# A change to a kernel

A Trainium2 kernel in raw Bass. Each change is traced through the code before it is run; then its result is given, and at the end why.

## The inputs

From the reference program:

~~~python
D_MODEL = 1024
BATCH = 1
SEQ = 256
DEPTH = 2
HEAD_DIM = 64
ATTN_WIDTH = D_MODEL // 2
ATTN_HEADS = ATTN_WIDTH // HEAD_DIM
KV_HEADS = 2
GROUP = ATTN_HEADS // KV_HEADS
IDX_HEADS = 16
IDX_DIM = 64
INDEX_TOPK = 256
Q_BLOCK = 128
CONV_WIDTH = D_MODEL // 4
CONV_KERNEL = 31
POOL_WIDTH = D_MODEL // 4
POOL_GROUPS = 4
POOL_GROUP_DIM = POOL_WIDTH // POOL_GROUPS
POOL_WINDOWS = (2, 4, 8, 16)
POOL_PAD = max(POOL_WINDOWS)
MIX_WIDTH = ATTN_WIDTH + CONV_WIDTH + POOL_WIDTH
D_FF = 4 * D_MODEL
PLE_DIM = 256
ROPE_THETA = 500000.0
ROPE_DIM = HEAD_DIM // 4
MAX_POS_OFFSET = 1024
NORM_EPS = 1e-6
LN_EPS = 1e-5
IN_SIZES = (
    ATTN_WIDTH,
    KV_HEADS * HEAD_DIM,
    KV_HEADS * HEAD_DIM,
    IDX_HEADS * IDX_DIM,
    IDX_DIM,
    IDX_HEADS,
    2 * CONV_WIDTH,
    POOL_WIDTH,
)
IN_WIDTH = int(sum(IN_SIZES))
IN_SPLITS = [int(v) for v in np.cumsum(IN_SIZES)[:-1]]
CHUNK = 64
EPS = 1e-6
LRU_WIDTH = D_MODEL
LRU_BLOCKS = 16
LRU_CONV = 4
LRU_C = 8.0
def setup_inputs(seed=0):
    out = dict(first_inputs(seed))
    for name, value in second_inputs(seed + 1).items():
        if name != "x":
            out[name + "_2"] = value
    return out
def setup_inputs(seed=0):
    import zlib
    import numpy as np
    out = dict(_drawn_inputs(seed))
    spreads = {}
    factors = {'conv_ln_b': 3.102,
     'ffn1_pre_g_2': 5.729,
     'ffn1_post_g_2': 8.0,
     'mix_pre_g_2': 2.745,
     'lru_conv_b_2': 5.661,
     'lru_b_a_2': 64.0,
     'lru_b_x_2': 64.0,
     'mix_post_g_2': 5.007,
     'ffn2_pre_g_2': 7.332,
     'ffn2_post_g_2': 26.484}
    for name, (base, spread) in spreads.items():
        noise = np.random.default_rng([zlib.crc32(name.encode()), seed]).standard_normal(out[name].shape)
        drawn = base * np.exp(spread * noise) if base else spread * noise
        out[name] = __import__('jax').numpy.asarray(drawn.astype(out[name].dtype))
    for name, factor in factors.items():
        out[name] = (out[name] * factor).astype(out[name].dtype)
    return out
~~~

## The kernel

This version passes the check below. Parts that the changes do not touch are left out, as marked.

~~~python
import math
from collections import Counter
import numpy as np
P = 128
S = 256
D = 1024
KT = D // P
LAYERS = 2
RING = 4
RAW = 4
CHUNK = 2048
SCRATCH = 1024
HALF = CHUNK // 2
# ... lines 14 to 17 left out
LN_EPS = 1e-5
TAPS = 31
TOPK = 64
# ... lines 21 to 34 stand in the diff
OFF = -1.0e30
UP1, DOWN1 = FFN1 // 256, FFN1 // 256
# ... lines 37 to 69 left out
def places():
    last, came, got = [-1] * RAW, [0] * RAW, []
    for s in range(TOTAL):
        slot = min(range(RAW // 2 if lent(s) else RAW), key=lambda n: last[n])
        came[slot] += 1
        got.append((slot, came[slot], last[slot]))
        last[slot] = s
# ... lines 77 to 83 stand in the diff
    def __init__(self, sem):
        self.sem, self.n = sem, 0
# ... lines 86 to 88 left out
    def do(self, ins, count=None, by=1):
        count = count or self.own
        ins.then_inc(count.sem, by)
        count.n += by
        self.latest = count
        return count.n
    def settle(self):
        if self.latest is not None:
            self.eng.wait_ge(self.latest.sem, self.latest.n)
class Bank:
    def __init__(self):
        self.free = None
    def take(self, pe, sem, value):
        if self.free is not None:
            pe.wait_ge(*self.free)
        self.free = (sem, value)
def build(nc, a, out):
# ... lines 106 to 109 left out
    ACT, ALU, AX = mybir.ActivationFunctionType, mybir.AluOpType, mybir.AxisListType
    with ExitStack() as ctx:
        place = [SCRATCH + 256]
        def sb(name, units, dtype=f32, at=None, shape=None):
            shape = shape or [P, units, S]
            if at is None:
                at = place[0]
                place[0] += -(-int(np.prod(shape[1:])) * 4 // 32) * 32
                assert place[0] <= 229344, (name, place[0])
            assert at + int(np.prod(shape[1:])) * 4 <= 229344, name
            return nc.alloc_sbuf_tensor_at(name, shape, dtype, offset=at)
        UNIT = S * 4
        raw_at = place[0]
        raw = sb("raw", 0, shape=[P, RAW, CHUNK])
        whi = sb("whi", 0, f32r, shape=[P, RING, CHUNK])
        wlo = sb("wlo", 0, f32r, shape=[P, RING, CHUNK])
# ... lines 126 to 130 left out
        bhi, blo = bhl[:, 0, :, :], bhl[:, 1, :, :]
        def unit(n):
            return R0 + n * UNIT
        FH = sb("FH", 0, at=unit(48), shape=[P, 4, 512])
        gain = sb("gain", 0, shape=[P, 2, D])
        cst_at = place[0]
# ... lines 137 to 143 stand in the diff
        vy = sb("vy", 0, shape=[P, 2])
        vh = sb("vh", 0, shape=[P, 2])
        vo = sb("vo", 0, shape=[P, 2])
# ... lines 147 to 154 stand in the diff
        free_at = place[0]
# ... lines 156 to 163 stand in the diff
        posi = sb("posi", 0, i32, shape=[P, S])
# ... lines 165 to 173 left out
        ZB = sb("ZB", 0, at=unit(4), shape=[P, 2, 512])
        KK = sb("KK", 2, at=unit(8))
# ... lines 176 to 189 stand in the diff
        PO = sb("PO", 2, at=unit(52))
# ... lines 191 to 197 stand in the diff
                                        enumerate(("ang", "turns", "posf", "ysin", "ycos")))
# ... lines 199 to 214 left out
        SCC = sb("SCC", 2, at=unit(11))
        XN2 = sb("XN2", 0, at=unit(22), shape=[P, D])
# ... lines 217 to 228 stand in the diff
        sem = {n: ctx.enter_context(nc.semaphore(n)) for n in names}
        def two(t, u):
            return t[:, u:u + 2, :].rearrange("p a n -> p (a n)")
        def wide(t, u=0, n=8):
            return t[:, u:u + n, :].rearrange("p a n -> p (a n)")
# ... lines 234 to 241 left out
        def cols(t):
            return slice(t * P, (t + 1) * P)
        def s1(L, name, j=0):
            return L * B1["end"] + B1[name] + j
        def s2(L, name, j=0):
# ... lines 247 to 251 left out
            def nxt(name, by=1):
                seen[name] += by
                eng.wait_ge(sem[name], seen[name])
            nxt.seen = seen
            return nxt
        with nc.Block() as block:
            @block.sync
            def _(sp):
                done = Counter()
                def load(s, parts=(0, 1)):
                    slot, _, before = PLACES[s]
# ... lines 263 to 265 left out
                            sp.wait_ge(sem["w_lo"], 2 * before + k + 1)
# ... lines 267 to 269 left out
                def load_taps(L, first, end):
                    for n in range(first, end):
                        k = PIECES * L + n
                        if n >= TAP_RING:
                            sp.wait_ge(sem["tap_used"], k - TAP_RING + 1)
                        sp.dma_start(tapw[n % TAP_RING][:, :, :].rearrange("p a n -> p (a n)"),
                                     a["taps"][k * P:(k + 1) * P, :]).then_inc(sem[f"tap_in{n % TAP_RING}"], 16)
                def load_par1(L):
                    sp.dma_start(par1[:, :], a["par1"][L * P:(L + 1) * P, :]).then_inc(sem["par_in"], 16)
# ... lines 279 to 292 left out
                for L in range(LAYERS):
                    for s in range(s1(L, "inp"), s1(L, "end")):
# ... lines 295 to 307 left out
                        if s == s1(L, "inp", 10):
                            if L:
                                sp.wait_ge(sem["split_free"], s1(L - 1, "ple") + 1)
                            load_taps(L, 0, 1)
                        if s == s1(L, "out", 2):
# ... lines 313 to 319 stand in the diff
                            sp.wait_ge(sem["h_ready"], 12 * L + 4)
                            load_gain(0, 4 * L + 3)
                        if s == s1(L, "ffn", 20) and L + 1 < LAYERS:
                            sp.wait_ge(sem["prod_ready"], 4 * L + 4)
                            sp.wait_ge(sem["p_ready"], L + 1)
                            load_par1(L + 1)
                for L in range(LAYERS):
                    for s in range(s2(L, "f1first"), s2(L, "f1first") + B2["end"]):
# ... lines 328 to 330 left out
                        if s == s2(L, "f1up", 9):
                            if L:
                                sp.wait_ge(sem["par_free"], L)
                            sp.wait_ge(sem["split_free"], s1(LAYERS - 1, "ple") + 1)
                            sp.dma_start(par2[:, 0:P2["end"]], a["par2"][L * P:(L + 1) * P, :]).then_inc(sem["par_in"], 16)
# ... lines 336 to 358 left out
            @block.gpsimd
# ... lines 360 to 366 stand in the diff
                    settle()
                    do(pool.tensor_tensor(r[:, t:t + 1], v[:, t:t + 1], half[:, 0:1], ALU.pow), counts[ready])
                def post(t, eps=EPS):
                    root(ssy, vy, ry, t, "ssy", "ry", eps)
                def pre(t):
# ... lines 372 to 381 stand in the diff
                for L in range(LAYERS):
                    if L:
                        pool.wait_ge(sem["split_free"], s1(L - 1, "ple") + 1)
                    do(pool.memset(YC[:, :, 0:SHIFTS - 1], 0.0))
                    do(pool.memset(W2[:, :, :], 0.0))
                    do(pool.memset(W4[:, :, :], 0.0))
# ... lines 388 to 393 stand in the diff
                    settle()
                    do(pool.tensor_tensor(W4[:, :, 3:end], W2[:, :, 3:end], W2[:, :, 1:end - 2], ALU.add))
# ... lines 396 to 404 left out
                                                  rc[lo_p:lo_p + 64, :], ALU.mult))
# ... lines 406 to 412 stand in the diff
                    for t in range(2):
# ... lines 414 to 416 left out
                for L in range(LAYERS):
                    if L == 0:
                        pool.wait_ge(sem["split_free"], s1(LAYERS - 1, "ple") + 1)
# ... lines 420 to 423 left out
                    for hd in range(RET_HEADS):
# ... lines 425 to 431 stand in the diff
                    for t in range(2):
# ... lines 433 to 436 left out
            def _(act):
# ... lines 438 to 444 stand in the diff
                    while at[0] <= 2 * min(upto, TOTAL - 1) + half_:
                        n = at[0]
                        s, k = divmod(n, 2)
                        if s >= RING and k == 0:
                            act.wait_ge(sem["split_free"], s - RING + 1)
                        c = slice(k * HALF, (k + 1) * HALF)
                        slot, came, _ = PLACES[s]
                        act.wait_ge(sem[f"w_in{2 * slot + k}"], 16 * came)
                        do(act.activation(whi[:, s % RING, c], raw[:, slot, c], ACT.Copy), counts["w_hi"])
                        at[0] += 1
                def used(s):
                    act.wait_ge(sem["split_free"], s + 1)
                def sq_y(t, bank, last, junk, scale=1.0 / 32):
                    for fb in range(2):
# ... lines 459 to 463 left out
                        do(act.activation(junk[:, :], acc[:, bank(t, fb), :], ACT.Square, scale=scale,
                                          accum_out=ssy[:, t, fb:fb + 1]), counts["ssy"])
                def sq_h(t, junk, event="h_ready"):
                    for fb in range(2):
# ... lines 468 to 470 left out
                        do(act.activation(junk[:, :], H[:, t, fcol(fb)], ACT.Square, scale=1.0 / 32,
                                          accum_out=ssh[:, t, fb:fb + 1]), counts["ssh"])
# ... lines 473 to 505 left out
                for L in range(LAYERS):
                    s0 = s1(L, "inp")
                    def copy(x, t):
                        bank = ub[:, 2 * x + t, :] if x < 2 else acc[:, 2 * (x - 2) + t, :]
# ... lines 510 to 530 left out
                    def relus(first, end):
                        for hd in range(first, end):
                            act.wait_ge(sem["dots_done"], IDX_HEADS * L + hd + 1)
                            if hd >= 3:
                                act.wait_ge(sem["relu_used"], IDX_HEADS * L + hd - 2)
                            bank = (ub[:, 3, :], ub[:, 0, :], acc[:, 1, :])[hd % 3]
                            do(act.activation(sm[:, hd % 3, :], bank[:, 0:RSPAN], ACT.Relu),
                               counts["relu_ready"])
                    def sigmoid(t):
                        if t:
                            used(s0 + 9)
# ... lines 542 to 554 stand in the diff
                        copy(0, 1)
# ... lines 556 to 582 left out
                    prep(s0 + 12)
# ... lines 584 to 591 stand in the diff
                        act.wait_ge(sem["sm_ready"], 4 * L + p + 1)
                        for hh in (2 * p, 2 * p + 1):
                            for t, (c0, c1) in enumerate(((0, P), (P, RSPAN))):
                                do(act.activation(sm[:, hh % 4, c0:c1], sm[:, hh % 4, c0:c1], ACT.Exp,
                                                  bias=rmax[:, hh, t:t + 1], accum_out=rsum[:, hh, t:t + 1]),
                                   counts["exp_ready"] if hh % 2 and t else None)
                    def turned(p):
                        act.wait_ge(sem["pt_done"], 4 * L + p + 1)
                        if p >= 2:
                            act.wait_ge(sem["pv_done"], 8 * L + 2 * p - 2)
                        r = 2 * (p % 2)
                        do(act.activation(turned_w[:, r:r + 2, :], ub[:, 2:4, 0:RSPAN], ACT.Copy), counts["pt_ready"])
                    def attended(h):
                        act.wait_ge(sem["pv_done"], HEADS * L + 4 * h + 4)
                        do(act.activation(two(bhi, 2 * h), acc[:, 2 * h, :], ACT.Copy), counts["ah"])
                    exps(0)
# ... lines 608 to 635 stand in the diff
                        sines()
# ... lines 637 to 790 left out
                    act.wait_ge(sem["par_in"], 16 * (LAYERS + L + 1))
# ... lines 792 to 875 left out
            def _(dve):
                line = Line(dve, Count(sem["dve_own"]))
# ... lines 878 to 885 stand in the diff
                    while at[0] <= 2 * min(upto, TOTAL - 1) + half_:
                        s, k = divmod(at[0], 2)
                        c = slice(k * HALF, (k + 1) * HALF)
                        dve.wait_ge(sem["w_hi"], at[0] + 1)
# ... lines 890 to 895 stand in the diff
                    gains_seen[slot] += 1
                    dve.wait_ge(sem[f"g_in{slot}"], 16 * gains_seen[slot])
# ... lines 898 to 948 left out
                    do(dve.tensor_scalar(yc, pf, -1.0, math.pi / 2, ALU.mult, ALU.add), counts["sin_in"])
# ... lines 950 to 976 left out
                for L in range(LAYERS):
# ... lines 978 to 983 left out
                    def rope(x):
# ... lines 985 to 990 left out
                        dve.wait_ge(sem["za"], 8 * L + ((3 if L else 2), 4, 6, 8)[x])
# ... lines 992 to 998 left out
                        do(dve.tensor_tensor(z4[:, :, :, 0:16], a4, b4, ALU.add), counts["zr"])
                    def index_sums(first, end):
                        for hd in range(first, end):
                            nxt("relu_ready")
                            settle()
                            for t, (c0, c1) in enumerate(((0, P), (P, RSPAN))):
                                do(dve.scalar_tensor_tensor(iacc[:, c0:c1], sm[:, hd % 3, c0:c1],
                                                            wi[:, t, hd:hd + 1], iacc[:, c0:c1],
                                                            ALU.mult, ALU.add), counts["relu_used"] if t else None)
# ... lines 1008 to 1016 stand in the diff
                        settle()
                        do(dve.tensor_tensor(lo_, src, hi_.bitcast(f32), ALU.subtract), counts[count])
# ... lines 1019 to 1039 left out
                    dve.wait_ge(sem["pads_ready"], L + 1)
# ... lines 1041 to 1058 left out
                    def masked(p):
                        nxt("scores_done")
                        if p >= 2:
                            dve.wait_ge(sem["pt_done"], 4 * L + p - 1)
# ... lines 1063 to 1071 left out
                    def scaled(p):
                        dve.wait_ge(sem["exp_ready"], 4 * L + p + 1)
# ... lines 1074 to 1080 left out
                    def attended_lo(h):
# ... lines 1082 to 1124 stand in the diff
                        angles_by_feature()
# ... lines 1126 to 1262 left out
                                    dve.wait_ge(sem["par_in"], 16 * (LAYERS + L + 1))
# ... lines 1264 to 1334 left out
                    dve.wait_ge(sem["par_in"], 16 * (LAYERS + L + 1))
# ... lines 1336 to 1355 left out
                                dve.wait_ge(sem["pads_ready"], LAYERS + 1)
# ... lines 1357 to 1457 left out
            def _(pe):
# ... lines 1459 to 1461 left out
                def fill(bank, event, by=1):
                    due[event] += by
                    bank.take(pe, sem[event], due[event])
# ... lines 1465 to 1472 left out
                        pe.wait_ge(sem["w_lo"], arrived[0])
                def give(last, event="split_free"):
                    last.then_inc(sem[event], 1)
# ... lines 1476 to 1571 left out
                    def take(b, t):
                        if gated and b == 0:
                            fill(U_[t], "fg")
                        else:
                            fill(U_[2 * b + t], "fp")
# ... lines 1577 to 1626 left out
                for L in range(LAYERS):
# ... lines 1628 to 1645 left out
                        pe.wait_ge(sem["zr"], 4 * L + n + 1)
# ... lines 1647 to 1663 left out
                    def dots(first, end):
                        for hd in range(first, end):
                            pe.wait_ge(sem["ze"], 7 * L + (3 if hd < 8 else 5))
                            place_, bank = ((U_[3], ub[:, 3, :]), (U_[0], ub[:, 0, :]), (A_[1], acc[:, 1, :]))[hd % 3]
# ... lines 1668 to 1678 left out
                    def pool_in(f):
# ... lines 1680 to 1685 left out
                        if f:
# ... lines 1687 to 1700 stand in the diff
                        give(block_in(0, 1, 0), "xz")
# ... lines 1702 to 1739 left out
                    def scores(p):
                        if p == 0:
                            pe.wait_ge(sem["ze"], 7 * L + 7)
                        due["masked_out"] += 1
                        for n in range(2):
                            U_[n].take(pe, sem["masked_out"], due["masked_out"])
                            last = pairs(ub[:, n, :], Q[:, p, :], KR, 64 * n)
                        give(last, "scores_done")
                    def turn_probs(p):
                        pe.wait_ge(sem["scaled"], 4 * L + p + 1)
                        due["pt_ready"] += 1
                        for n in range(2):
                            U_[2 + n].take(pe, sem["pt_ready"], due["pt_ready"])
# ... lines 1753 to 1756 left out
                    def mix_values(p):
                        h, u = divmod(p, 2)
                        pe.wait_ge(sem["pt_ready"], 4 * L + p + 1)
                        if u == 0:
                            A_[2 * h].take(pe, sem["prod_ready"], 4 * L + (1, 3)[h])
# ... lines 1762 to 1770 left out
                    def taps(count):
                        for n in range(taken[0], taken[0] + count):
# ... lines 1773 to 1785 stand in the diff
                    scores(0)
# ... lines 1787 to 1789 left out
                    for p in range(3):
# ... lines 1791 to 1794 left out
                            mix_values(p - 1)
# ... lines 1796 to 1807 stand in the diff
                    for f in range(2):
                        last = pe.matmul(ub[:, 0, f * S:(f + 1) * S],
                                         par1[:, P1["pool_w"] + f * P:P1["pool_w"] + (f + 1) * P], PO[:, f, :],
# ... lines 1811 to 1846 stand in the diff
                    hid0 += 16
                    pe.wait_ge(sem["p_ready"], L + 1)
                    for t in range(2):
                        due["pd"] += 1
                        for fb in range(2):
                            U_[2 * t + fb].take(pe, sem["pd"], due["pd"])
# ... lines 1853 to 1873 left out
                for L in range(LAYERS):
# ... lines 1875 to 1880 left out
                        pe.wait_ge(sem["has"], 4 * L + p + 1)
# ... lines 1882 to 1892 left out
                            pe.wait_ge(sem["qk_ready"], 8 * (L + 1))
# ... lines 1894 to 2002 left out
                    tail(s2(L, "mix", 0), lambda i: 8 + i, acc_bank, lambda: turn(0, acc_bank, XN2, "xn_ready"),
                         ready=mixed, first=lambda: turn_m(1), early=1)
# ... lines 2005 to 2022 left out
        f, lo = n // 2, 64 * (n % 2)
# ... lines 2024 to 2030 left out
def units_of(v):
    v = v.reshape(v.shape[0] // P, P, -1)
    return v.transpose(1, 0, 2).reshape(P, -1)
def blocks(w, n):
    out = np.zeros((P, n, P), np.float32)
    for f in range(n):
        out[0:64, f, 0:64] = w[2 * f]
        out[64:P, f, 64:P] = w[2 * f + 1]
    return out.reshape(P, n * P)
# ... lines 2040 to 2043 left out
def column_chunks(m):
    return m.reshape(-1, 2, P, D).transpose(0, 2, 1, 3).reshape(-1, P, CHUNK)
# ... lines 2046 to 2063 stand in the diff
    out = np.zeros((P, 8, 2, 64), np.float32)
    for f in range(8):
# ... lines 2066 to 2070 left out
def lay_out(v):
    w, par1, par2, ps, gains, taps = [], [], [], [], [], []
    heads = [half * 4 + f for f in range(4) for half in range(2)]
    for l in range(LAYERS):
# ... lines 2075 to 2077 left out
        first = np.concatenate([ki, k, vv, wi, np.zeros((D, 512 - IN_WIDE), np.float32)], axis=1)
# ... lines 2079 to 2083 left out
        w += in_order({"first": block_chunks(v["w_up"][l][:, 0:1024]), "up": chunks(tiles(v["w_up"][l])),
                       "down": column_chunks(v["w_down"][l])}, ffn1_order())
        w += [column_chunks(v["ple_proj"][l]), block_chunks(v["ple_gate"][l])]
# ... lines 2087 to 2094 stand in the diff
        parts = {}
# ... lines 2096 to 2102 left out
        xa, ya, q, k, vv, g, sb, sc, sh, gates = np.split(m, [1024, 2048, 3072, 4096, 6144, 8192, 9216, 10240, 11264], axis=1)
# ... lines 2104 to 2147 left out
~~~

## The check

Each version is built for the chip and then run in the instruction-level simulator with its race detector on. The run must end, and the outputs must be finite and agree with the reference within bounds. A version can fail by a data race, a semaphore race, a deadlock, NaN or inf, wrong values, a read of memory that it has not written, or a refusal by the build. The simulator fills memory that was never written with NaN and refuses most reads of bytes that still belong to an earlier tile.

## Change 1, to the kernel above

~~~diff
--- before.py
+++ after.py
@@ -21,14 +21,14 @@
 IDX_HEADS = 16
 HEADS = 8
 RET_HEADS = 4
-GROUPS = 4
-SHIFTS = 16
+GROUPS = 8
+SHIFTS = 9
 PIECE = 8
 PIECES = GROUPS * SHIFTS // PIECE
-TAP_RING = 4
-PAIRS = S // 2
+TAP_RING = 5
+QUADS = S // 4
 RSPAN = 384
-TAPS_AT = (16, 16, 12, 12, 8)
+TAPS_AT = (40, 16, 8, 8, 0)
 IN_WIDE = 336
 MASKED = -3.0e38
 TAKEN = -3.3e38
@@ -77,7 +77,7 @@
     return got
 PLACES = places()
 FFN_AT = {(0, "f1"): 2, (0, "f2"): 3, (1, "f1"): 4, (1, "f2"): 5}
-P1 = dict(conv_b=0, ln_g=4, ln_b=8, pool_scale=12, conv_pw=14, pool_w=1038, end=1294)
+P1 = dict(ln_g=0, ln_b=2, pool_scale=4, conv_pw=6, pool_w=518, conv_b=774, end=1030)
 P2 = dict(conv_w=0, conv_b=32, b_a=40, b_x=48, lam=56, sc_w=64, w_ax=88, end=1112, place=1624)
 K = dict(ident=0, tri=128, rcount=256, freqs=768, freq=776, end=778)
 class Count:
@@ -137,7 +137,7 @@
         cst = sb("cst", 0, shape=[P, K["end"]])
         tS = sb("tS", 0, shape=[P, 2, 512])
         tX = sb("tX", 0, shape=[P, 2, 512])
-        half = sb("half", 0, shape=[P, 2])
+        half = sb("half", 0, shape=[P, 4])
         ssy = sb("ssy", 0, shape=[P, 2, 2])
         ssh = sb("ssh", 0, shape=[P, 2, 2])
         sso = sb("sso", 0, shape=[P, 2])
@@ -147,8 +147,8 @@
         ry = sb("ry", 0, shape=[P, 2])
         rh = sb("rh", 0, shape=[P, 2])
         ro = sb("ro", 0, shape=[P, 2])
-        cvar = sb("cvar", 0, shape=[P, 2])
-        crs = sb("crs", 0, shape=[P, 2])
+        cstat = sb("cstat", 0, shape=[P, 5, 4])
+        cvar, crs, csum, cneg, csq = (cstat[:, n, :] for n in range(5))
         spare = sb("spare", 0, shape=[P, 2])
         small = sb("small", 0, shape=[P, 8, 8])
         trig2 = sb("trig2", 3)
@@ -156,8 +156,6 @@
         ident = cst[:, 0:P]
         tri = cst[:, K["tri"]:K["tri"] + P]
         par1 = sb("par1", 0, shape=[P, P1["end"]])
-        means = sb("means", 0, shape=[P, P])
-        spread = sb("spread", 0, shape=[P, 2, 64])
         pthl = sb("pthl", 0, f32r, shape=[P, 2, 2, S])
         PT = sb("PT", 2)
         pos1 = sb("pos1", 0, i32, shape=[P, 2])
@@ -176,14 +174,14 @@
         KI, KR = KK[:, 0, :], KK[:, 1, :]
         V1 = sb("V1", 0, at=unit(10), shape=[P, 2, P])
         QI = sb("QI", 8, at=unit(12))
-        tapw = [sb(f"tapw{n}", 0, at=unit(u), shape=[P, PIECE, P]) for n, u in enumerate((32, 4, 12, 16))]
+        tapw = [sb(f"tapw{n}", 0, at=unit(u), shape=[P, PIECE, P]) for n, u in enumerate((32, 4, 12, 16, 0))]
         Q = sb("Q", 4, at=unit(20))
         Z0 = sb("Z0", 0, at=unit(36), shape=[P, 2, S])
         iacc = sb("iacc", 0, at=unit(24), shape=[P, RSPAN])
         work = sb("work", 0, at=unit(26), shape=[P, 2, RSPAN])
-        cacc = sb("cacc", 0, at=unit(30), shape=[P, GROUPS, PAIRS])
-        YT = sb("YT", 0, at=unit(36), shape=[P, 2, GROUPS, 2, 64])
-        YC = sb("YC", 0, at=unit(40), shape=[P, GROUPS, SHIFTS - 1 + PAIRS])
+        cacc = sb("cacc", 0, at=unit(46), shape=[P, 4, S])
+        YT = sb("YT", 0, at=unit(36), shape=[P, 2, S])
+        YC = sb("YC", 0, at=unit(40), shape=[P, GROUPS, SHIFTS - 1 + QUADS])
         UP = sb("UP", 0, at=unit(43), shape=[P, 2, 16 + S])
         W2 = sb("W2", 0, at=unit(46), shape=[P, 2, 16 + S])
         W4 = sb("W4", 0, at=unit(49), shape=[P, 2, 16 + S])
@@ -191,7 +189,7 @@
         bias = sb("bias", 0, at=unit(54), shape=[P, RSPAN])
         sm = sb("sm", 0, at=unit(56), shape=[P, 4, RSPAN])
         turned_w = sb("turned_w", 0, at=unit(24), shape=[P, 4, RSPAN])
-        cact = sb("cact", 0, at=unit(62), shape=[P, GROUPS, PAIRS])
+        cact = sb("cact", 0, at=unit(62), shape=[P, 2, S])
         XN1 = sb("XN1", 0, at=unit(16), shape=[P, D])
         junk1 = sb("junk1", 0, at=unit(20), shape=[P, 512])
         ang, turns, posf, ysin, ycos = (sb(n, 1, at=unit(56 + k)) for k, n in
@@ -217,12 +215,11 @@
         junk2 = sb("junk2", 0, at=unit(26), shape=[P, 512])
         acc = ctx.enter_context(nc.psum_tensor("acc", [P, 4, 512], f32))
         ub = ctx.enter_context(nc.psum_tensor("ub", [P, 4, 512], f32))
-        rb = acc[:, 3, S:S + PAIRS]
         names = ("x_in0 x_in1 cst_in cst2_in pos_in posi_in par_in p_in decay_in g_in0 g_in1 w_in0 w_in1 w_in2 w_in3 w_in4 w_in5 w_in6 w_in7 out_done w_hi w_lo split_free "
                  "act_own dve_own pool_own ssy ssh ry rh y_free h_ready xn_ready tr_done xh x_ready half_done pd us "
                  "a_out hx hh hid sg_ready act_out in_free qk_ready cd_ready xz za zr zt ze scaled ah dots_done relu_ready relu_used "
-                 "scores_done masked_out sm_ready exp_ready pt_done pt_ready pv_done tap_in0 tap_in1 tap_in2 tap_in3 tap_used "
-                 "spare_ready cz yt_done yc_ready c_ready mean_done ha_ready sq_ready stat_done var_ready rstd_ready spread_ready rb_ready sig_ready "
+                 "scores_done masked_out sm_ready exp_ready pt_done pt_ready pv_done tap_in0 tap_in1 tap_in2 tap_in3 tap_in4 tap_used "
+                 "spare_ready cz yt_done yc_ready c_ready cneg_ready sq_ready var_ready rstd_ready cn_ready ct_done sig_ready "
                  "pool_in pool_out pads_ready aux_ready prod_ready sin_in sin_ready p_ready gates_done root_in "
                  "root_ready coef_ready has xs sd md sigs exd va vah oq ro sm2 pv2 rp rph rx sc2 mh mx mixed par_free "
                  "va_done fa fg fp fr").split()
@@ -313,7 +310,9 @@
                             sp.wait_ge(sem["ze"], 7 * L + 5)
                             load_taps(L, 1, 2)
                             sp.wait_ge(sem["dots_done"], IDX_HEADS * (L + 1))
-                            load_taps(L, 2, PIECES)
+                            load_taps(L, 2, 4)
+                            sp.wait_ge(sem["ze"], 7 * L + 7)
+                            load_taps(L, 4, PIECES)
                         if s == s1(L, "ffn", 10):
                             sp.wait_ge(sem["xn_ready"], 8 * L + 8)
                             load_gain(1, 4 * L + 4)
@@ -360,7 +359,7 @@
             def _(pool):
                 line = Line(pool, Count(sem["pool_own"]))
                 do, settle, nxt = line.do, line.settle, waiter(pool)
-                counts = {n: Count(sem[n]) for n in ("ry", "rh", "ro", "rstd_ready", "pads_ready", "pool_out", "spare_ready")}
+                counts = {n: Count(sem[n]) for n in ("ry", "rh", "ro", "rstd_ready", "pads_ready", "pool_out", "spare_ready", "w_lo")}
                 def root(ss, v, r, t, event, ready, eps):
                     nxt(event, 2)
                     do(pool.tensor_scalar(v[:, t:t + 1], ss[:, t, 0:1], ss[:, t, 1:2], eps, ALU.add, ALU.add))
@@ -372,10 +371,6 @@
                     root(ssh, vh, rh, t, "ssh", "rh", EPS)
                 do(pool.memset(half[:, :], -0.5))
                 do(pool.memset(spare[:, :], 0.0), counts["spare_ready"])
-                do(pool.memset(means[:, :], 0.0))
-                settle()
-                do(pool.memset(means[0:64, 0:64], 1.0 / 256))
-                do(pool.memset(means[64:P, 64:P], 1.0 / 256))
                 settle()
                 pre(0)
                 pre(1)
@@ -388,6 +383,15 @@
                     do(pool.memset(UP[:, :, 0:16], 0.0), counts["pads_ready"])
                     if L == 0:
                         pool.wait_ge(sem["cst2_in"], 16)
+                    s0 = s1(L, "inp")
+                    pool.wait_ge(sem["w_lo"], 2 * (s0 + 12))
+                    counts["w_lo"].n = 2 * (s0 + 12)
+                    for s in (s0 + 12, s0 + 13):
+                        for k in range(2):
+                            c = slice(k * HALF, (k + 1) * HALF)
+                            pool.wait_ge(sem["w_hi"], 2 * s + k + 1)
+                            do(pool.tensor_tensor(wlo[:, s % RING, c], raw[:, PLACES[s][0], c],
+                                                  whi[:, s % RING, c].bitcast(f32), ALU.subtract), counts["w_lo"])
                     nxt("pool_in")
                     end = 16 + S
                     do(pool.tensor_tensor(W2[:, :, 1:end], UP[:, :, 1:end], UP[:, :, 0:end - 1], ALU.add))
@@ -406,7 +410,7 @@
                     settle()
                     do(pool.tensor_tensor(PO[:, :, :], PO[:, :, :], UP[:, :, 16:end], ALU.subtract), counts["pool_out"])
                     nxt("var_ready")
-                    do(pool.tensor_tensor(crs[:, :], cvar[:, :], half[:, :], ALU.pow), counts["rstd_ready"])
+                    do(pool.tensor_tensor(crs[0:QUADS, :], cvar[0:QUADS, :], half[0:QUADS, :], ALU.pow), counts["rstd_ready"])
                     for t in range(2):
                         post(t)
                         pre(t)
@@ -425,7 +429,7 @@
                         nxt("oq", 2)
                         do(pool.tensor_scalar(vo[:, :], sso[:, :], 0.5, EPS, ALU.mult, ALU.add))
                         settle()
-                        do(pool.tensor_tensor(ro[:, :], vo[:, :], half[:, :], ALU.pow), counts["ro"])
+                        do(pool.tensor_tensor(ro[:, :], vo[:, :], half[:, 0:2], ALU.pow), counts["ro"])
                     for t in range(2):
                         post(t)
                         pre(t)
@@ -438,7 +442,7 @@
                 line = Line(act, Count(sem["act_own"]))
                 do, settle, nxt = line.do, line.settle, waiter(act)
                 counts = {n: Count(sem[n]) for n in (
-                    "fr fg w_hi ssy ssh xh a_out hh sg_ready act_out relu_ready exp_ready pt_ready c_ready za ze ah "
+                    "fr fg w_hi ssy ssh xh a_out hh sg_ready act_out relu_ready exp_ready pt_ready za ze ah "
                     "yc_ready pool_in sq_ready sig_ready sin_ready root_ready oq rph mh vah sigs exd").split()}
                 at = [0]
                 def prep(upto, half_=1):
@@ -542,13 +546,13 @@
                         else:
                             nxt("cz")
                         do(act.activation(tS[:, t, 0:S], acc[:, 3 * t, S:2 * S], ACT.Sigmoid), counts["act_out"])
-                    def even_and_odd(b):
+                    def phases():
                         nxt("yt_done")
-                        for i in range(2):
-                            r = slice(64 * i, 64 * i + 64)
-                            src = acc[r, b, :].rearrange("p (g m i) -> p g m i", g=2, i=2)[:, :, :, i]
-                            do(act.activation(YC[r, 2 * b:2 * b + 2, SHIFTS - 1:], src, ACT.Copy),
-                               counts["yc_ready"] if i else None)
+                        for i in range(4):
+                            r = slice(32 * i, 32 * i + 32)
+                            src = ub[r, :, :].rearrange("p b (g m i) -> p (b g) m i", g=2, i=4)[:, :, :, i]
+                            do(act.activation(YC[r, :, SHIFTS - 1:], src, ACT.Copy),
+                               counts["yc_ready"] if i == 3 else None)
                     if L == 0:
                         prep(s0 + 4)
                         copy(0, 0)
@@ -584,8 +588,7 @@
                     sigmoid(1)
                     prep(s0 + 13)
                     turned_in(3)
-                    even_and_odd(0)
-                    even_and_odd(1)
+                    phases()
                     used(s0 + 10)
                     do(act.activation(UP[:, :, 16:], units(acc[:, 2, :]), ACT.Copy), counts["pool_in"])
                     def exps(p):
@@ -608,28 +611,24 @@
                     for p in range(4):
                         if p < 3:
                             exps(p + 1)
-                        if p == 1:
-                            prep(s0 + 14)
                         if p == 3:
                             attended(0)
-                            act.wait_ge(sem["tap_used"], PIECES * (L + 1))
-                            act.wait_ge(sem["par_in"], 16 * (L + 1))
-                            for g in range(GROUPS):
-                                do(act.activation(cacc[:, g, :], acc[:, 3, cols(g)], ACT.Identity,
-                                                  bias=par1[:, P1["conv_b"] + g:P1["conv_b"] + g + 1]),
-                                   counts["c_ready"] if g == GROUPS - 1 else None)
                         turned(p)
-                    nxt("ha_ready")
-                    do(act.activation(tS[:, 0, :], wide(cacc, 0, GROUPS), ACT.Square), counts["sq_ready"])
+                    nxt("cneg_ready")
+                    for j in range(4):
+                        do(act.activation(tS[0:QUADS, 0, 0:S], cacc[0:QUADS, j, :], ACT.Square,
+                                          bias=cneg[0:QUADS, j:j + 1], accum_out=csq[0:QUADS, j:j + 1]),
+                           counts["sq_ready"] if j == 3 else None)
+                    attended(1)
                     act.wait_ge(sem["spare_ready"], 1)
                     do(act.activation(spare[:, 1:2], spare[:, 0:1], ACT.Silu))
-                    attended(1)
-                    nxt("ha_ready")
-                    for g in range(GROUPS):
-                        do(act.activation(cact[:, g, :], cacc[:, g, :], ACT.Silu,
-                                          bias=par1[:, P1["ln_b"] + g:P1["ln_b"] + g + 1],
-                                          scale=par1[:, P1["ln_g"] + g:P1["ln_g"] + g + 1]),
-                           counts["sig_ready"] if g == GROUPS - 1 else None)
+                    prep(s0 + 14)
+                    nxt("ct_done")
+                    for f in range(2):
+                        do(act.activation(cact[:, f, :], ub[:, 2, f * S:(f + 1) * S], ACT.Silu,
+                                          bias=par1[:, P1["ln_b"] + f:P1["ln_b"] + f + 1],
+                                          scale=par1[:, P1["ln_g"] + f:P1["ln_g"] + f + 1]),
+                           counts["sig_ready"] if f else None)
                     so, sf = s1(L, "out"), s1(L, "ffn")
                     prep(so + 3)
                     if L == 0:
@@ -878,8 +877,8 @@
                 do, settle, nxt = line.do, line.settle, waiter(dve)
                 counts = {n: Count(sem[n]) for n in (
                     "fp w_lo y_free h_ready xn_ready x_ready hx hid us pd xs sd md rp rx mx mixed sm2 va root_in coef_ready "
-                    "par_free p_ready in_free zr masked_out scaled qk_ready relu_used sm_ready prod_ready ha_ready "
-                    "var_ready spread_ready sin_in c_ready has").split()}
+                    "par_free p_ready in_free zr masked_out scaled qk_ready relu_used sm_ready prod_ready cneg_ready "
+                    "var_ready cn_ready sin_in c_ready has").split()}
                 at = [0]
                 gains_seen = [0, 0]
                 def lo(upto, half_=1):
@@ -890,6 +889,9 @@
                         do(dve.tensor_tensor(wlo[:, s % RING, c], raw[:, PLACES[s][0], c], whi[:, s % RING, c].bitcast(f32),
                                              ALU.subtract), counts["w_lo"])
                         at[0] += 1
+                def split_by_pool(s):
+                    at[0] = counts["w_lo"].n = 2 * s + 2
+                    dve.wait_ge(sem["w_lo"], at[0])
                 def used(s):
                     dve.wait_ge(sem["split_free"], s + 1)
                 def gain_in(slot):
@@ -1008,9 +1010,7 @@
                     def gated(t):
                         nxt("act_out")
                         settle()
-                        x, y = (z.rearrange("p (g d) -> p g d", d=64).unsqueeze(2).broadcast_to([P, GROUPS, 2, 64])
-                                for z in (acc[:, 3 * t, 0:S], tS[:, t, 0:S]))
-                        do(dve.tensor_tensor(YT[:, t, :, :, :], x, y, ALU.mult), counts["in_free"])
+                        do(dve.tensor_tensor(YT[:, t, :], acc[:, 3 * t, 0:S], tS[:, t, 0:S], ALU.mult), counts["in_free"])
                     def split(hi_, lo_, src, count):
                         settle()
                         do(dve.tensor_copy(hi_, src))
@@ -1082,43 +1082,52 @@
                         nxt("ah")
                         do(dve.tensor_tensor(two(blo, 2 * h), acc[:, 2 * h, :], two(bhi, 2 * h).bitcast(f32),
                                              ALU.subtract), counts["prod_ready"])
+                    def biased():
+                        dve.wait_ge(sem["par_in"], 16 * (L + 1))
+                        dve.wait_ge(sem["pool_out"], L + 1)
+                        dve.wait_ge(sem["tap_used"], PIECES * (L + 1))
+                        for b, bank in enumerate((3, 1)):
+                            row = par1[0:QUADS, P1["conv_b"] + b * P:P1["conv_b"] + (b + 1) * P]
+                            do(dve.tensor_tensor(
+                                cacc[0:QUADS, :, cols(b)].rearrange("p j (g c) -> p g j c", c=32),
+                                acc[0:QUADS, bank, :].rearrange("p (g j c) -> p g j c", g=4, c=32),
+                                row.rearrange("p (g c) -> p g c", c=32).unsqueeze(2).broadcast_to([QUADS, 4, 4, 32]),
+                                ALU.add), counts["c_ready"])
                     masked(0)
                     masked(1)
                     scaled(0)
-                    lo(s0 + 12)
                     masked(2)
                     scaled(1)
-                    lo(s0 + 13, 0)
                     masked(3)
                     scaled(2)
-                    lo(s0 + 13)
+                    biased()
                     scaled(3)
-                    lo(s0 + 14, 0)
-                    dve.wait_ge(sem["par_in"], 16 * (L + 1))
-                    nxt("mean_done")
                     settle()
-                    do(dve.tensor_tensor(cacc[:, :, :], cacc[:, :, :], acc[:, 3, 0:PAIRS].unsqueeze(1).broadcast_to([P, GROUPS, PAIRS]),
-                                         ALU.subtract), counts["ha_ready"])
+                    do(dve.tensor_reduce(csum[0:QUADS, :], cacc[0:QUADS, :, :], AX.X, ALU.add))
+                    settle()
+                    do(dve.tensor_scalar(cneg[0:QUADS, :], csum[0:QUADS, :], -1.0 / S, None, ALU.mult), counts["cneg_ready"])
+                    split_by_pool(s0 + 13)
                     attended_lo(0)
                     nxt("aux_ready")
                     for f in range(2):
                         do(dve.tensor_scalar(tX[:, 0, f * S:(f + 1) * S], ub[:, 0, f * S:(f + 1) * S],
                                              par1[:, P1["pool_scale"] + f:P1["pool_scale"] + f + 1], None, ALU.mult))
                     split(two(bhi, 6), two(blo, 6), tX[:, 0, :], "prod_ready")
-                    nxt("stat_done")
-                    do(dve.tensor_scalar(cvar[:, :], acc[:, 3, 0:2], LN_EPS, None, ALU.add), counts["var_ready"])
+                    nxt("sq_ready")
+                    do(dve.tensor_scalar(cvar[0:QUADS, :], csq[0:QUADS, :], 1.0 / S, LN_EPS, ALU.mult, ALU.add),
+                       counts["var_ready"])
+                    attended_lo(1)
+                    lo(s0 + 14, 0)
+                    nxt("rstd_ready")
+                    settle()
+                    for j in range(4):
+                        do(dve.tensor_scalar(cacc[0:QUADS, j, :], cacc[0:QUADS, j, :], cneg[0:QUADS, j:j + 1],
+                                             crs[0:QUADS, j:j + 1], ALU.add, ALU.mult),
+                           counts["cn_ready"] if j == 3 else None)
                     lo(s0 + 14)
-                    nxt("rstd_ready")
-                    do(dve.tensor_copy(spread[:, :, :], crs[:, :].unsqueeze(2).broadcast_to([P, 2, 64])),
-                       counts["spread_ready"])
-                    nxt("rb_ready")
-                    settle()
-                    do(dve.tensor_tensor(cacc[:, :, :], cacc[:, :, :], rb.unsqueeze(1).broadcast_to([P, GROUPS, PAIRS]), ALU.mult),
-                       counts["ha_ready"])
-                    attended_lo(1)
                     nxt("aux_ready")
-                    split(*(z[:, 4:6, :].rearrange("p f (m j) -> p f m j", j=2) for z in (bhi, blo)),
-                          ub[:, 0:2, 0:S].rearrange("p j (f m) -> p f m j", f=2), "prod_ready")
+                    split(*(z[:, 4:6, :].rearrange("p f (m j) -> p f j m", j=4) for z in (bhi, blo)),
+                          ub[:, 0, :].rearrange("p (f j m) -> p f j m", f=2, j=4), "prod_ready")
                     so, sf = s1(L, "out"), s1(L, "ffn")
                     lo(so + 3)
                     if L == 0:
@@ -1687,14 +1696,14 @@
                             give(last)
                     def turn_conv():
                         pe.wait_ge(sem["in_free"], 2 * L + 2)
-                        for b in range(2):
-                            fill(A_[b], "yc_ready")
+                        for b in range(4):
+                            fill(U_[b], "yc_ready", 0 if b else 1)
                             for g in (2 * b, 2 * b + 1):
                                 for t in range(2):
                                     c = (g % 2) * S + t * P
-                                    last = pe.transpose(acc[:, b, c:c + P],
-                                                        YT[:, t, g, :, :].rearrange("p a d -> p (a d)"), ident)
-                            give(last, "yt_done")
+                                    four = YT[:, t, g * 32:(g + 1) * 32].unsqueeze(1).broadcast_to([P, 4, 32])
+                                    last = pe.transpose(ub[:, b, c:c + P], four, ident)
+                        give(last, "yt_done")
                     if L == 0:
                         block_in(0, 0, 0)
                         turn(1, acc_bank, XN1, "xn_ready")
@@ -1773,13 +1782,14 @@
                             g, q = divmod(n, SHIFTS)
                             piece, k = divmod(n, PIECE)
                             if n == 0:
-                                fill(A_[3], "c_ready")
-                            if n % (2 * SHIFTS) == 0:
-                                pe.wait_ge(sem["yc_ready"], 2 * L + g // 2 + 1)
+                                pe.wait_ge(sem["yc_ready"], L + 1)
+                            if n % (4 * SHIFTS) == 0:
+                                fill(A_[1 if n else 3], "c_ready")
                             if k == 0:
-                                pe.wait_ge(sem[f"tap_in{piece % TAP_RING}"], 16 * (2 * L + piece // TAP_RING + 1))
-                            last = pe.matmul(acc[:, 3, cols(g)], tapw[piece % TAP_RING][:, k, :], YC[:, g, q:q + PAIRS],
-                                             start=q == 0, stop=q == SHIFTS - 1)
+                                slot, turn_ = piece % TAP_RING, piece // TAP_RING + 1
+                                pe.wait_ge(sem[f"tap_in{slot}"], 16 * (L * -(-(PIECES - slot) // TAP_RING) + turn_))
+                            last = pe.matmul(acc[0:QUADS, 3 if g < 4 else 1, cols(g % 4)], YC[:, g, q:q + QUADS],
+                                             tapw[piece % TAP_RING][:, k, :], start=q == 0, stop=q == SHIFTS - 1)
                             if k == PIECE - 1:
                                 give(last, "tap_used")
                         taken[0] += count
@@ -1796,12 +1806,6 @@
                         taps(TAPS_AT[2 + p])
                     mix_values(2)
                     turn_probs(3)
-                    nxt("c_ready")
-                    fill(A_[3], "ha_ready")
-                    for g in range(GROUPS):
-                        last = pe.matmul(acc[:, 3, 0:PAIRS], means[:, :], cacc[:, g, :],
-                                         start=g == 0, stop=g == GROUPS - 1)
-                    give(last, "mean_done")
                     pe.wait_ge(sem["par_in"], 16 * (L + 1))
                     nxt("pool_out")
                     U_[0].take(pe, sem["prod_ready"], 4 * L + 2)
@@ -1811,36 +1815,33 @@
                                          start=True, stop=True)
                     give(last, "aux_ready")
                     mix_values(3)
-                    nxt("sq_ready")
-                    fill(A_[3], "var_ready")
-                    for g in range(GROUPS):
-                        last = pe.matmul(acc[:, 3, 0:2], tS[:, 0, cols(g)], means[:, 0:P:64],
-                                         start=g == 0, stop=g == GROUPS - 1)
-                    give(last, "stat_done")
-                    def last_values():
-                        nxt("spread_ready")
-                        fill(A_[3], "ha_ready")
-                        give(pe.matmul(rb, spread[:, :, :].rearrange("p a b -> p (a b)"), ident, start=True, stop=True),
-                             "rb_ready")
+                    def turn_normed():
+                        nxt("cn_ready")
+                        fill(U_[2], "sig_ready")
+                        for f in range(2):
+                            for j in range(4):
+                                c = f * S + j * QUADS
+                                last = pe.transpose(ub[:, 2, c:c + QUADS], cacc[0:QUADS, j, cols(f)],
+                                                    ident[0:QUADS, 0:QUADS])
+                        give(last, "ct_done")
                     def conv_out():
                         nxt("sig_ready")
-                        for place_ in U_[0:2]:
-                            place_.take(pe, sem["prod_ready"], 4 * L + 4)
+                        U_[0].take(pe, sem["prod_ready"], 4 * L + 4)
                         for f in range(2):
-                            for g in range(GROUPS):
-                                for j in range(2):
-                                    r = slice(64 * j, 64 * j + 64)
-                                    c = P1["conv_pw"] + (g * 2 + f) * P
-                                    last = pe.matmul(ub[:, j, f * PAIRS:(f + 1) * PAIRS], par1[r, c:c + P],
-                                                     cact[r, g, :], start=g == 0, stop=g == GROUPS - 1)
+                            for g in range(2):
+                                c = P1["conv_pw"] + (g * 2 + f) * P
+                                last = pe.matmul(ub[:, 0, f * S:(f + 1) * S], par1[:, c:c + P], cact[:, g, :],
+                                                 start=g == 0, stop=g == 1)
                         give(last, "aux_ready")
                     so, sf, sp_, sg = (s1(L, n) for n in ("out", "ffn", "ple", "gate"))
                     def made(i):
                         if i == 4:
+                            turn_normed()
+                        if i == 5:
                             conv_out()
                         pe.wait_ge(sem["prod_ready"], 4 * L + i // 2 + 1)
                     tail(so, lambda i: OUT_ORDER[i], acc_bank, lambda: turn(0, acc_bank, XN1, "xn_ready"),
-                         ready=made, first=last_values, early=1)
+                         ready=made)
                     nxt.seen["h_ready"] = 12 * L + 4
                     ffn(sf, ffn1_order(), "pd", 28, hid0, lambda: turn(1, acc_bank, XN1, "xn_ready"),
                         lambda: turn(0, acc_bank, H[:, 0, :], "h_ready"))
@@ -2046,18 +2047,15 @@
 def block_chunks(m):
     k, n = m.shape
     return m.reshape(k // 512, 4, P, n // 512, 512).transpose(3, 0, 2, 1, 4).reshape(-1, P, CHUNK)
-def twice(v):
-    v = v.reshape(GROUPS, 64, -1).transpose(1, 0, 2).reshape(64, -1)
-    return np.concatenate([v, v], axis=0)
 def shifts(dw):
-    out = np.zeros((GROUPS, SHIFTS, 2, 64, 2, 64), np.float32)
-    c = np.arange(64)
+    out = np.zeros((GROUPS, SHIFTS, 4, 32, 4, 32), np.float32)
+    c = np.arange(32)
     for q in range(SHIFTS):
-        for i in range(2):
-            for j in range(2):
-                k = 2 * q + i - j
+        for i in range(4):
+            for j in range(4):
+                k = 4 * q - 2 + i - j
                 if 0 <= k < TAPS:
-                    out[:, q, i, c, j, c] = dw[k].reshape(GROUPS, 64)
+                    out[:, q, i, c, j, c] = dw[k].reshape(GROUPS, 32)
     out = out.reshape(PIECES, PIECE, P, P).transpose(0, 2, 1, 3)
     return np.ascontiguousarray(out).reshape(PIECES * P, PIECE * P)
 def both_gates(w_a, w_x):
@@ -2087,8 +2085,8 @@
         gains += [v[n][l] for n in ("norm_mix_pre", "norm_mix_post", "norm_mlp_pre", "norm_mlp_post")]
         cp = v["conv_pw"][l]
         par1.append(np.concatenate(
-            [twice(v["conv_b"][l]), twice(v["conv_ln_g"][l]), twice(v["conv_ln_b"][l]), units_of(v["pool_scale"][l]),
-             twice(cp), blocks(v["pool_w"][l], 2)], axis=1))
+            [units_of(v["conv_ln_g"][l]), units_of(v["conv_ln_b"][l]), units_of(v["pool_scale"][l]), units_of(cp),
+             blocks(v["pool_w"][l], 2), np.broadcast_to(v["conv_b"][l], (P, 2 * P))], axis=1))
         taps.append(shifts(v["conv_dw"][l]))
         ps.append(feature_major(v["p"][l, 0]).reshape(P, 2 * S))
     for l in range(LAYERS):
~~~

### Trace

1. Hunks in order.
   - Constants: GROUPS 8, SHIFTS 9, so PIECES = 72/8 = 9; TAP_RING 5; QUADS 64; TAPS_AT sums to 72.
   - `P1` is reordered, end 1030.
   - `half` is [P,4]; `cstat` holds five [P,4] vectors; `means` and `spread` go.
   - `tapw` gains unit 0; `cacc` moves to unit 46 as [P,4,256]; `YT`, `YC` and `cact` change shape; `rb` goes.
   - Semaphores are renamed.
   - SP splits the tap loads.
   - Pool takes over the `wlo` splits of s0+12 and s0+13 and drops the `means` memsets.
   - ACT gets `phases`, four Squares and two Silus.
   - DVE gets `split_by_pool`, `biased` and new statistics.
   - PE gets a four-bank `turn_conv`, swapped tap operands, `turn_normed` and a shorter `conv_out`.
   - Host: `shifts` and the `par1` layout.

2. Does `par1` match its offsets? ln_g is 2 columns, ln_b 2, pool_scale 2, conv_pw 2·256 = 512 ending at 518, pool_w 256 ending at 774, broadcast conv_b 256 ending at 1030. Column `6 + (g*2+f)*P` is row unit g, output half f. It matches.

3. Is the convolution the same sum? `YC[32i+c, g, 8+m]` holds token 4m+i, so `YC[:, g, q:q+64]` at column m is token 4(m+q-8)+i. Output token 4m+j with tap k needs token 4m+j-30+k, giving k = 4q-2+i-j, the line in `shifts`. For j=3, k=30: 4q+i = 35, so q=8, i=3. For j=0, k=0: 4q+i = 2, so q=0, i=2. Every tap is reached once, and Pool zeroes columns 0 to 7.

4. Tap operands: stationary [128,64], moving [128,128], output `acc[0:64, 3 or 1, cols(g%4)]`. Four groups share a bank one after another, so a later `start` clears only bits of groups already finished; data stays. n=0 fills bank 3 and n=36 fills bank 1. `mix_values` uses banks 0 and 2, so neither is disturbed.

5. Tap ring. Pieces 0 to 4 go to slots 0 to 4, pieces 5 to 8 to slots 0 to 3. For L=1 slot 3 the wait is 16·(2 + turn), as ceil(6/5) = 2; for slot 4 it is 16·(1+1), as ceil(5/5) = 1. Piece 5 at L=0 waits `tap_used` ≥ 1; at L=1 k=14 waits ≥ 10, layer 1's first piece. Piece 8 waits for four pieces used.
   Can SP block ACT? `prep(s0+13)` precedes `phases`, and the taps need `phases`. The old piece 7 also required `tap_used` 4 from the same point, after the same prep, so the load of that chunk must already precede the block. The added `ze` 7L+7 comes before `phases` on ACT and opens no cycle. Unit 0's earlier owner is declared in left-out lines.

6. Can `w_lo` be met by the wrong engine's increments? Pool waits 2(s0+12) before its first increment and makes four. DVE's `split_by_pool(s0+13)` waits 2(s0+14) before any further `lo`. The two producers are therefore ordered, and SP and PE thresholds keep a single meaning. Pool waits `w_hi` 2s+k+1; ACT reached that only after `w_in` and `split_free`, so raw has arrived and the ring slot is free.
   Pool needs DVE to have finished s0+11 beforehand. The removed `lo(s0+12)` was the first visible call, and the earlier one is left out.

7. `turn_conv`: b=0 adds one to due `yc_ready`, the others zero; ACT increments on i=3 only, and `yt_done` is given once and awaited once. The output stays inside each bank, and ACT's read spans four banks, which the Trainium skill's advanced-details page allows on this chip. The `(b g)` merge is regular: 2·256 = 512.
   Data operand: `[P,4,32]` with a zero step, 128 columns. Reads may repeat, and the zero step lies in a free dimension. The builder's shape test is not printed. The placement of this call among other uses of the `ub` banks is left out too.

8. `biased` waits parameters, `pool_out` and all nine pieces. `cacc` covers units 46 to 49, over W2 and the start of W4; `pool_out` is the end of that Pool chain. UP ends at 45.125 and YC at 42.25, so both are clear. The output view is (g step 32, j step 256, c step 1), the bias view (g, 0, c): three free dimensions, one PSUM input, partitions starting at 0. `c_ready` rises to 2L+1 for bank 3 and 2L+2 for bank 1, as the two fills expect.

9. Does DVE waiting in `biased` hang PE? Before `turn_probs(3)`, PE needs `scaled` only up to 3, and `scaled(2)` precedes `biased`. The last taps (8, 8, 0) are issued inside the p loop, ahead of `turn_probs(3)`. No cycle.

10. Statistics. The sum covers 256 channels per token, and `cneg` = -sum/256. Each Square uses bias `cneg` with its accumulator in `csq`, then /256 + LN_EPS. Pool raises to -0.5 with the widened `half`; DVE computes (x + cneg)·crs. RAW links: `settle` before the reduce and before `cneg`, then `cneg_ready`, `sq_ready`, `var_ready`, `rstd_ready`. All touch rows 0:64 only, and no unwritten row is read.
    The four Squares overwrite the same junk `tS[0:64,0,0:S]` without a wait between them. The Trainium skill describes ScalarE as strict FIFO, and no one reads the junk. DVE's earlier read of `tS` in `gated` precedes `cneg_ready`.

11. Late waits. ACT: Squares, `attended(1)`, prep(s0+14), `ct_done`. DVE: `attended_lo(0)`, pool split, `sq_ready`, `attended_lo(1)`, `lo(s0+14,0)`, normalise. `prod_ready` goes 1, 2, 3, 4 as before. PE's `made(4)` needs `cn_ready`, which depends on the first half of chunk s0+14 being split; that slot was freed by s0+10. PE has chunks up to s0+13 from Pool, so it reaches i=4 without s0+14. At i=4 it waits `prod_ready` 4L+3, at i=6 4L+4, after `conv_out` at i=5. It closes.

12. `turn_normed`: eight [64,128] to [128,64] transposes fill `ub` bank 2, freed after `pt_ready`; columns are f·256 + j·64 + m. Silu applies per-channel gain and bias on partitions. `conv_out` keeps (j m) order, and `split` writes `p f (m j) -> p f j m`, restoring token order. Bank 0 was released at `prod_ready` 4L+2. ACT's parameters are covered through PE's `par_in` wait before `ct_done`.

13. Space shrinks: `par1` falls from 5176 to 4120 bytes, and two 512-byte tiles go. Second-half tiles laid over this area are left out, though the `par2` load waits for the last `ple` use.

14. Weighing: no printed line yields a fault. The riskiest new access is Pool's `wlo` write under the shared `w_lo` semaphore, closed by `pool.wait_ge(sem["w_lo"], 2 * (s0 + 12))` together with `dve.wait_ge(sem["w_lo"], at[0])`. Remaining doubt lies in the zero-step transpose operand, the junk overwrites, and the unseen `ub` bank order. The forecast is a pass.

Verdict before the run: it passes the check (chance of passing: 76 in 100).

### Result

The version was refused by the build.

~~~text
AssertionError: matmul: the stationary operand (lhsT) lowers to [[512, 128], [0, 4], [1, 32]], which must be a [K, M] pattern with exactly one free dimension (got 3 dims including the partition dim); slice or rearrange lhsT so its free dims merge (the compiler back end: "RHS AP can only have one free dimension")
  line 2143, in kernel: build(nc, drams, out)
  line 1466, in build: @block.tensor
  line 1747, in _: turn_conv()
  line 1705, in turn_conv: last = pe.transpose(ub[:, b, c:c + P], four, ident)
~~~

## Why change 1 failed

Another version passed the same check. Against the failing version (the hunks that bear on the fault; one other is left out):

~~~diff
--- before.py
+++ after.py
@@ -548,11 +548,11 @@
                         do(act.activation(tS[:, t, 0:S], acc[:, 3 * t, S:2 * S], ACT.Sigmoid), counts["act_out"])
                     def phases():
                         nxt("yt_done")
-                        for i in range(4):
-                            r = slice(32 * i, 32 * i + 32)
-                            src = ub[r, :, :].rearrange("p b (g m i) -> p (b g) m i", g=2, i=4)[:, :, :, i]
-                            do(act.activation(YC[r, :, SHIFTS - 1:], src, ACT.Copy),
-                               counts["yc_ready"] if i == 3 else None)
+                        for g in range(4):
+                            src = acc[32 * g:32 * g + 32, 0, :].rearrange("p (f m i) -> p f m i", f=2, i=4)
+                            for i in range(4):
+                                do(act.activation(YC[32 * i:32 * i + 32, 2 * g:2 * g + 2, SHIFTS - 1:], src[:, :, :, i], ACT.Copy),
+                                   counts["yc_ready"] if i == 3 else None)
                     if L == 0:
                         prep(s0 + 4)
                         copy(0, 0)
@@ -1696,13 +1696,11 @@
                             give(last)
                     def turn_conv():
                         pe.wait_ge(sem["in_free"], 2 * L + 2)
-                        for b in range(4):
-                            fill(U_[b], "yc_ready", 0 if b else 1)
-                            for g in (2 * b, 2 * b + 1):
-                                for t in range(2):
-                                    c = (g % 2) * S + t * P
-                                    four = YT[:, t, g * 32:(g + 1) * 32].unsqueeze(1).broadcast_to([P, 4, 32])
-                                    last = pe.transpose(ub[:, b, c:c + P], four, ident)
+                        fill(A_[0], "yc_ready", 4)
+                        for f in range(2):
+                            for t in range(2):
+                                c = f * S + t * P
+                                last = pe.transpose(acc[:, 0, c:c + P], YT[:, t, cols(f)], ident)
                         give(last, "yt_done")
                     if L == 0:
                         block_in(0, 0, 0)
@@ -1781,14 +1779,14 @@
                         for n in range(taken[0], taken[0] + count):
                             g, q = divmod(n, SHIFTS)
                             piece, k = divmod(n, PIECE)
-                            if n == 0:
-                                pe.wait_ge(sem["yc_ready"], L + 1)
-                            if n % (4 * SHIFTS) == 0:
-                                fill(A_[1 if n else 3], "c_ready")
+                            if n % (2 * SHIFTS) == 0:
+                                pe.wait_ge(sem["yc_ready"], 4 * L + g // 2 + 1)
+                            if q == 0 and g < 2:
+                                fill(A_[(3, 1)[g]], "c_ready")
                             if k == 0:
                                 slot, turn_ = piece % TAP_RING, piece // TAP_RING + 1
                                 pe.wait_ge(sem[f"tap_in{slot}"], 16 * (L * -(-(PIECES - slot) // TAP_RING) + turn_))
-                            last = pe.matmul(acc[0:QUADS, 3 if g < 4 else 1, cols(g % 4)], YC[:, g, q:q + QUADS],
+                            last = pe.matmul(acc[0:QUADS, (3, 1)[g % 2], cols(g // 2)], YC[:, g, q:q + QUADS],
                                              tapw[piece % TAP_RING][:, k, :], start=q == 0, stop=q == SHIFTS - 1)
                             if k == PIECE - 1:
                                 give(last, "tap_used")
@@ -2055,7 +2053,7 @@
             for j in range(4):
                 k = 4 * q - 2 + i - j
                 if 0 <= k < TAPS:
-                    out[:, q, i, c, j, c] = dw[k].reshape(GROUPS, 32)
+                    out[:, q, i, c, j, c] = dw[k].reshape(2, 4, 32).transpose(1, 0, 2).reshape(GROUPS, 32)
     out = out.reshape(PIECES, PIECE, P, P).transpose(0, 2, 1, 3)
     return np.ascontiguousarray(out).reshape(PIECES * P, PIECE * P)
 def both_gates(w_a, w_x):
~~~

The build refuses `pe.transpose(ub[:, b, c:c + P], four, ident)` in `turn_conv`. The operand is `YT[:, t, g * 32:(g + 1) * 32].unsqueeze(1).broadcast_to([P, 4, 32])`. `YT` is [P, 2, 256], so a partition row holds 512 elements and the operand lowers to `[[512, 128], [0, 4], [1, 32]]`. The two free dimensions cannot merge: merging needs the outer step to equal 32·1 = 32, and it is 0. `pe.transpose` passes its data as the stationary operand (the message calls it lhsT), which must be [K, M] with exactly one free dimension. That rule comes from the message; the TensorE page gives only the side: its `out = in.T @ identity`, beside `lhsT.T @ rhs`, makes the data the stationary operand.

The removed code did its duplication in DVE's write, `YT[:, t, :, :, :]`, so its transpose read `YT[:, t, g, :, :]` through `"p a d -> p (a d)"`, contiguous and mergeable.

The repair transposes `YT[:, t, cols(f)]`, 128 contiguous columns, into bank 0 of `acc`, and ACT's `phases` writes each 32-partition block to four partition ranges of `YC`, one phase of the tokens to each. The new `yc_ready` counts, the tap group order and the `shifts` permutation follow from that. This cures the fault: no repeated stationary operand remains. The one hunk left out does not bear on it.

On a chip. The build refuses this version, so no program exists and nothing reaches a chip.

The trace in hindsight. Step 7 went wrong. It reached the operand, "`[P,4,32]` with a zero step, 128 columns", and closed it with "Reads may repeat, and the zero step lies in a free dimension." A DMA source may repeat, by the DMA page; that says nothing of a matrix operand. The step then set the shape test aside as not printed, though the patterns could be compared: the removed line collapsed its operand with `rearrange("p a d -> p (a d)")`, while the new one hands over two free dimensions with steps 0 and 1, which no rearrangement merges. The same step noted the length, 128, but not that the transposed data sits on the stationary side.

Step 14 named the zero-step operand as remaining doubt, yet ranked the shared `w_lo` semaphore as the riskiest access, and its "no printed line yields a fault" is false: the `four` line does. Its other doubts were the Square outputs overwriting one junk area and the unseen order of the `ub` banks. The build stopped before either was tried, so no run shows whether the checker would have objected there.

To carry over. When a change feeds a matmul or transpose a broadcast or rearranged view, write out its [step, count] pairs and check that the stationary side merges to a single free dimension (DoubleRow aside); a zero step beside a unit step, with counts 4 and 32 as here, does not.
